# A change to a kernel

A Trainium2 kernel in Tile for eight cores. Each change is traced through the code before it is run; then its result is given, and at the end why.

## The inputs

From the reference program:

~~~python
D_MODEL = 2048
BATCH = 1
SEQ = 256
DEPTH = 1
MEM_LEN = 256
RWKV_HEADS = 16
RWKV_HEAD_DIM = 64
RWKV_WIDTH = RWKV_HEADS * RWKV_HEAD_DIM
ATT_Q_HEADS = 16
ATT_KV_HEADS = 4
ATT_HEAD_DIM = 64
ATT_WIDTH = ATT_Q_HEADS * ATT_HEAD_DIM
ATT_KV_WIDTH = ATT_KV_HEADS * ATT_HEAD_DIM
MIX_WIDTH = RWKV_WIDTH + ATT_WIDTH
WINDOW = 128
BLOCK = 128
DECAY_RANK = 96
ICLR_RANK = 96
VRES_RANK = 64
GATE_RANK = 256
GN_EPS = 64e-5
RWKV_COLS = 3 * RWKV_WIDTH + 2 * DECAY_RANK + 2 * ICLR_RANK + GATE_RANK
IN_COLS = RWKV_COLS + ATT_WIDTH + 2 * ATT_KV_WIDTH
N_BUCKETS = 32
MAX_DISTANCE = 128
XATT_HEADS = 4
XATT_HEAD_DIM = 128
XATT_WIDTH = XATT_HEADS * XATT_HEAD_DIM
N_GROUPS = 4
EXPERTS_PER_GROUP = 8
TOP_K = 2
D_EXPERT = 512
EPS = 1e-6
NEG_INF = -1e30
kernel_name = "hymba_rwkv7_swa_hmoe_encoder"
~~~

The reference program's inputs, by name, type and shape, before any split over the cores:

~~~text
x: bfloat16 [1, 256, 2048]
mem: bfloat16 [1, 256, 2048]
w_in: bfloat16 [1, 2048, 5248]
shift_prev: bfloat16 [1, 3712]
shift_next: bfloat16 [1, 3712]
decay_w0: bfloat16 [1, 2, 1024]
decay_w2: bfloat16 [1, 2, 96, 1024]
iclr_a0: bfloat16 [1, 2, 1024]
iclr_a2: bfloat16 [1, 2, 96, 1024]
gate_w2: bfloat16 [1, 256, 1024]
vres_v0: bfloat16 [0, 1024]
vres_w1: bfloat16 [0, 1024, 64]
vres_w2: bfloat16 [0, 64, 1024]
k_k: bfloat16 [1, 1024]
k_a: bfloat16 [1, 1024]
r_k: bfloat16 [1, 1024]
ln_x_gain: bfloat16 [1, 1024]
ln_x_bias: bfloat16 [1, 1024]
att_sink: bfloat16 [1, 16]
att_out_gain: bfloat16 [1, 1024]
rel_bias_table: bfloat16 [32, 16]
w_out: bfloat16 [1, 2048, 2048]
norm_mix: bfloat16 [1, 2048]
norm_xatt: bfloat16 [1, 2048]
mem_norm: bfloat16 [1, 2048]
xatt_wq: bfloat16 [1, 2048, 512]
xatt_wk: bfloat16 [1, 2048, 512]
xatt_wv: bfloat16 [1, 2048, 512]
xatt_wo: bfloat16 [1, 512, 2048]
norm_moe: bfloat16 [1, 2048]
router_coarse_w: bfloat16 [1, 2048, 4]
router_coarse_b: bfloat16 [1, 4]
router_fine_w: bfloat16 [1, 2048, 32]
router_fine_b: bfloat16 [1, 4, 8]
expert_w_gate: bfloat16 [1, 4, 8, 2048, 512]
expert_w_up: bfloat16 [1, 4, 8, 2048, 512]
expert_w_down: bfloat16 [1, 4, 8, 512, 2048]
final_norm: bfloat16 [2048]
~~~

## The kernel

This version passes the check below. Parts that the changes do not touch are left out, as marked.

~~~python
import math
import ml_dtypes
import numpy as np
import concourse.bass as bass
from concourse import mybir
F = mybir.dt.float32
B = mybir.dt.bfloat16
A = mybir.ActivationFunctionType
ALU = mybir.AluOpType
AX = mybir.AxisListType.X
G8 = [list(range(8))]
LAM = math.exp(-0.5)
EPS = 1e-6
GN_EPS = 64e-5
T = 256
CAP = 64
ALL8 = ("core_a", "core_b", "hbm")
def input_shard_spec():
    last = {2: (None, ALL8), 3: (None, None, ALL8), 4: (None, None, None, ALL8)}
    return {
        "decay_w0": last[3], "decay_w2": last[4], "iclr_a0": last[3], "iclr_a2": last[4],
        "gate_w2": last[3], "k_k": last[2], "k_a": last[2], "r_k": last[2],
# ... lines 23 to 30 left out
def _t5_bucket(rel):
    nb, max_exact = 16, 8
    n = np.abs(rel)
    large = max_exact + (np.log(np.maximum(n, max_exact).astype(np.float32) / max_exact)
                         / math.log(128 / max_exact) * (nb - max_exact)).astype(np.int32)
    large = np.minimum(large, nb - 1)
    return np.where(rel > 0, nb, 0) + np.where(n < max_exact, n, large)
CONST_COLS = ["s0", "i0", "s1", "i1", "m2", "a2", "a4", "a8", "a16", "a32", "a64", "b2", "b4", "b8", "b16", "b32", "b64", "blk"]
def _constants():
    p, q = np.arange(128)[:, None], np.arange(128)[None, :]
    same = lambda m: (p // m) == (q // m)
    c = dict(s0=p < q, i0=p <= q, s1=p > q, i1=p >= q, m2=same(2), blk=same(64))
    for n in (2, 4, 8, 16, 32, 64):
        off = same(2 * n) & ~same(n)
# ... lines 45 to 56 left out
DBG = None
def kernel(tc, ins, outs):
    nc = tc.nc
    from contextlib import ExitStack
    with ExitStack() as st:
        _body(tc, nc, ins, outs[0], st)
def _body(tc, nc, ins, out, st):
    V, S, P, PE, SY = nc.vector, nc.scalar, nc.gpsimd, nc.tensor, nc.sync
    def dbg(name, ap):
        if DBG is not None:
            d = nc.dram_tensor("dbg_" + name, list(ap.shape), ap.dtype)
            DBG[name] = "dbg_" + name
            SY.dma_start(out=d[tuple(slice(None) for _ in ap.shape)], in_=ap)
    pp = st.enter_context(tc.sbuf_pool(name="persist", bufs=1))
    m = st.enter_context(tc.sbuf_pool(name="mid", bufs=1))
    dram = st.enter_context(tc.tile_pool(name="dram", bufs=1, space=bass.MemoryType.DRAM))
    psp = st.enter_context(tc.psum_pool(name="psum", bufs=5))
    psb = st.enter_context(tc.psum_pool(name="psumb", bufs=3))
    def ps(shape=(128, 512), dt=F):
        return psp.tile(list(shape), dt, name="ps", tag="ps")
    def pb(shape=(128, 512), dt=F):
        return psb.tile(list(shape), dt, name="pb", tag="pb")
    def pt(shape, dt, name, pool=None, tag=None):
        return (pool or pp).tile(list(shape), dt, name=name, tag=tag or name)
    def mtile(shape, dt, name, tag=None):
        return m.tile(list(shape), dt, name=name, tag=tag or name)
# ... lines 83 to 90 left out
    W = {}
    W1N = 4
    SLOT = {}
    PIECES = [512 * i for i in range(9)]
    def load_w(pool, tag, kind, e, half):
        t = pool.tile([128, 4096], B, name="w", tag=tag)
        src = {"g": wg, "u": wu, "d": wd}[kind][0, e, 0].rearrange("(p k) c -> p (k c)", p=128)
        for a_, b_ in zip(PIECES[:-1], PIECES[1:]):
            SY.dma_start(out=t[:, a_:b_], in_=src[:, half * 4096 + a_:half * 4096 + b_])
        SLOT[kind, e, half] = (pool, tag)
        W[kind, e, half] = t[:].rearrange("p (k c) -> p k c", k=2 if kind == "d" else 8)
# ... lines 102 to 105 left out
    LR = 3072
# ... lines 107 to 110 left out
    V.memset(rowA[:], 0.0)
    xt = mtile([128, 2, 2048], B, "xt", "E0")
    for t in range(2):
        SY.dma_start(out=xt[:, t, :], in_=ins["x"][0, t * 128:(t + 1) * 128, :])
# ... lines 115 to 121 left out
    P.dma_start(out=cf[:], in_=d_coef[bass.ds(pid_p * 80, 80), :])
    rcol = {}
    nrow = [0]
    def loadrow(q, name, src, n=1):
        i = nrow[0]
        rcol[name] = i
        nrow[0] += n
        q.dma_start(out=rowB[i:i + n, :], in_=src)
# ... lines 130 to 134 left out
    for n in ("k_k", "k_a", "r_k", "ln_x_gain", "ln_x_bias", "att_out_gain"):
        loadrow(P, n, rows(ins[n][:, :]))
    loadrow(P, "nmem", rows(ins["mem_norm"][:, :]), 16)
    loadrow(P, "nx", rows(ins["norm_xatt"][:, :]), 2)
    loadrow(P, "nmoe", rows(ins["norm_moe"][:, :]), 2)
# ... lines 140 to 145 left out
    def load_win(n, gate=None):
        parts = dict(specs)[n]
        tot = sum(x[1] for x in parts)
        t = e.tile([128, 16, tot], B, name="win_" + n)
        if gate is not None:
            P.tensor_copy(t[0:1, 0, 0:1], gate)
        o = 0
        for off, w in parts:
            SY.dma_start(out=t[:, :, o:o + w], in_=win[:, :, bass.ds(off, w)])
            o += w
        wcols[n] = t
# ... lines 157 to 174 left out
    C = {n: cst[:, 128 * i:128 * (i + 1)] for i, n in enumerate(CONST_COLS)}
    C["ident"] = identb[:]
    P.tensor_copy(blkf[:], C["blk"])
    vecA = pt([128, 18], F, "vecA")
    vec = pt([128, 36], F, "vec")
    p_ = ps((128, 18), B)
    PE.transpose(p_[:], rowA[:], identb[0:18, 0:18])
    V.tensor_copy(vecA[:], p_[:])
    def vc(name, j=0, parts=slice(0, 128)):
        i = rcol[name] + j
        return vec[parts, i:i + 1]
    def c0(dst, a, b):
        V.tensor_tensor(dst, a, b, ALU.add)
        V.tensor_scalar(dst, dst, -1.0, 1.0, ALU.mult, ALU.add)
    c0(dv[0:80, 3:4], vecA[0:80, 16:17], vecA[0:80, 17:18])
    def rsqrt(dst, src, scale, bias, tmp, parts=slice(0, 128)):
        S.activation(tmp, src, A.Ln, bias=bias[parts], scale=scale)
        S.activation(dst, tmp, A.Exp, bias=ZB[parts], scale=-0.5)
    def sigmoid_of_negexp(ap, parts=slice(0, 128)):
        S.activation(ap, ap, A.Ln, bias=ONEB[parts], scale=1.0)
        S.activation(ap, ap, A.Exp, bias=ZB[parts], scale=-1.0)
# ... lines 196 to 208 left out
    P.dma_start(out=oh[:], in_=d_onehot[:, :])
    bmv = mtile([128, 3, 512], F, "bmv", "H7")
    P.dma_start(out=bmv[:, 2, :], in_=d_maskvec[:, :].broadcast_to((128, 512)))
    tb = mtile([32, 2], B, "tb")
    P.dma_start(out=tb[:], in_=ins["rel_bias_table"][:, :])
    sk_b = mtile([128, 2], B, "sk_b")
    P.dma_start(out=sk_b[:], in_=ins["att_sink"][:, :].broadcast_to((128, 2)))
    sk = mtile([128, 2], F, "sk")
    P.tensor_copy(sk[:], sk_b[:])
    fnb_b = pt([128, 256], B, "fnb_b", e)
    rb_b = pt([128, 36], B, "rb_b", e)
    P.dma_start(out=fnb_b[:], in_=ins["final_norm"][:].unsqueeze(0).broadcast_to((128, 256)))
    P.dma_start(out=rb_b[:, 0:4], in_=ins["router_coarse_b"][:, :].broadcast_to((128, 4)))
    P.dma_start(out=rb_b[:, 4:36], in_=ins["router_fine_b"][:, :, :].rearrange("o a b -> o (a b)").broadcast_to((128, 32)))
    P.dma_start(out=ohc[:], in_=d_eye8[bass.ds(pid_p, 1), :].broadcast_to((128, 8)))
    P.tensor_copy(fnb[:], fnb_b[:])
    P.tensor_copy(rbias[:], rb_b[:])
    sq = mtile([128, 2048], B, "sq", "H1")[:]
    class Hl(list):
        def at(self, k, a, t=slice(0, 256)):
            return self[k // 8][:, k % 8, a, t]
    def transposed_hilo(src, ncol, name, pt_, ngrp, alloc, sq):
# ... lines 231 to 237 left out
        for k4 in range(4):
            p_ = pt_((128, 4, 256), B)
            banks.append(p_)
            for k in range(4):
                for t in range(2):
                    kk = k4 * 4 + k
                    PE.transpose(p_[:, k, t * 128:(t + 1) * 128], src[:, t, kk * 128:(kk + 1) * 128], C["ident"])
            if k4 % ngrp == ngrp - 1:
                for k in range(4):
                    for j in range(k4 - ngrp + 1, k4 + 1):
                        kk = j * 4 + k
                        last = S.activation(hl.at(kk, 0), banks[j][:, k, :], A.Copy, scale=ncol(kk))
                        V.scalar_tensor_tensor(hl.at(kk, 1), banks[j][:, k, :], ncol(kk), hl.at(kk, 0), ALU.mult, ALU.subtract)
        rsqrt(rstd[:], ss[:], 1.0 / 2048, EPSB, tmp[:])
        return hl, rstd
    def bcast_tok(rstd, name, pt_, pool):
        dg = pt([128, 2, 128], F, name + "_dg", pool)
        for t in range(2):
            V.tensor_scalar(dg[:, t, :], identf[:], rstd[:, t:t + 1], None, ALU.mult)
        p_ = pt_((128, 256))
        PE.matmul(p_[:], onesf[:], dg[:].rearrange("p a b -> p (a b)"), start=True, stop=True)
        r = pt([128, 256], F, name, pool)
        V.tensor_copy(r[:], p_[:])
        return r
# ... lines 262 to 266 left out
    dw, aw, gw = ins["decay_w2"], ins["iclr_a2"], ins["gate_w2"]
    for name, src, n, row0 in (("w0", dw[0, 0], 96, 0), ("w1", dw[0, 1], 96, 96), ("a0", aw[0, 0], 96, 192), ("a1", aw[0, 1], 96, 288), ("g", gw[0], 256, 384)):
        lmap[name] = []
        r = 0
        while r < n:
            R, off = divmod(row0 + r, 80)
            c = min(80 - off, n - r)
            SY.dma_start(out=lw[off:off + c, li, :], in_=src[r:r + c, :])
            lmap[name].append((li, R))
            li += 1
            r += c
    last_mm = [None]
    def proj(n, w, pt_):
        p_ = pt_((128, 256))
        t = wcols[n]
        for n_ in range(16):
            k = (n_ % 4) * 4 + n_ // 4
            PE.matmul(p_[0:w], t[:, k, :], hl.at(k, 0), start=(n_ == 0), stop=False)
            last_mm[0] = PE.matmul(p_[0:w], t[:, k, :], hl.at(k, 1), start=False, stop=(n_ == 15))
        return p_
    rbcs = {}
    def padded(n, w, pt_):
        p_ = proj(n, w, pt_)
        u = pt([w, 258], F, "up_" + n, e)
        P.memset(u[:, 0:1], 0.0)
        P.memset(u[:, 257:258], 0.0)
        if "x" not in rbcs:
            rbcs["x"] = bcast_tok(rstd, "rbc", ps, e)
        V.tensor_tensor(u[:, 1:257], p_[0:w], rbcs["x"][0:w], ALU.mult)
        return u
    def shift(u, w, cc, mp, mn, o):
        V.tensor_scalar(o, u[:, 1:257], cc, None, ALU.mult)
        V.scalar_tensor_tensor(o, u[:, 0:256], mp, o, ALU.mult, ALU.add)
        return V.scalar_tensor_tensor(o, u[:, 2:258], mn, o, ALU.mult, ALU.add)
    def bcast(pairs):
        with tc.collective(replica_groups=G8, shared_outs=[o for o, _, _, _ in pairs], sems=len(pairs)) as cc:
            incs = []
            for (o, i, mode, pat), sem in zip(pairs, cc.sems):
                incs.append(cc.remote_dma_broadcast_einops(o, i, remote_sem=sem, **{mode: pat}))
            for (o, i, mode, pat), sem, inc in zip(pairs, cc.sems, incs):
                cc.wait_inc(sem, inc, acquire=[o])
    with chain():
        hl, rstd = transposed_hilo(xt, lambda k: vecA[:, k:k + 1], "x", ps, 4, lambda i: mtile([128, 8, 2, 256], B, "x_hl", f"E{2 + i}"), sq)
        u = padded("lr", 80, ps)
        lr_mm = last_mm[0]
        s80 = slice(0, 80)
        sl = pt([80, 256], F, "s_lr", e)
        lr_shift = shift(u, 80, dv[0:80, 3:4], vecA[0:80, 16:17], vecA[0:80, 17:18], sl[:])
# ... lines 315 to 326 left out
    with chain(), tc.issue_after(lr_mm.ins), tc.issue_after(lrs_done.ins):
        uk = padded("k", 128, ps)
        with tc.issue_after(last_mm[0].ins):
            p_ = ps((128, 36), B)
            PE.transpose(p_[:], rowB[:], identb[0:36, 0:36])
            V.tensor_copy(vec[:], p_[:])
            c0(dv[:, 0:1], vc("mup0"), vc("mun0"))
            c0(dv[:, 1:2], vc("mup1"), vc("mun1"))
            c0(dv[:, 2:3], vc("mup2"), vc("mun2"))
            V.tensor_scalar(dv[:, 4:6], vec[:, rcol["w0"]:rcol["w0"] + 2], -1.0, None, ALU.mult)
            V.tensor_scalar(dv[:, 6:8], vec[:, rcol["a0"]:rcol["a0"] + 2], -1.0, None, ALU.mult)
            V.tensor_scalar(dv[:, 8:9], vc("k_a"), -1.0, 1.0, ALU.mult, ALU.add)
        shift(uk, 128, dv[:, 1:2], vc("mup1"), vc("mun1"), kc)
        ur = padded("r", 128, ps)
        shift(ur, 128, dv[:, 0:1], vc("mup0"), vc("mun0"), rc)
    with tc.issue_after(lrs_done.ins):
# ... lines 343 to 345 left out
        for h in range(2):
            p_ = pb()
            PE.matmul(p_[:], tb[:, h:h + 1].broadcast_to((32, 128)), oh[:], start=True, stop=True)
            bv = bmv[:, h, :]
            V.tensor_tensor(bv, p_[:], bmv[:, 2, :], ALU.add)
            dsc = dram.tile([128, 512], F, name=f"dsc{h}")
            P.dma_start(out=dsc[:], in_=bv)
            for qb in range(2):
                P.dma_start(out=bias[:, h, qb, :], in_=bass.AP(tensor=dsc[:].tensor, offset=255 - 128 * qb, ap=[[511, 128], [1, 256]]))
    mt = mtile([128, 2, 2048], B, "mt", "E0")
    P.tensor_copy(mt[0:1, 0, 0:1], lrg[0:1, 0, 0, 0:1])
    P.tensor_copy(mt[0:1, 1, 0:1], lrg[0:1, 0, 0, 0:1])
    for t in range(2):
        SY.dma_start(out=mt[:, t, :], in_=ins["mem"][0, t * 128:(t + 1) * 128, :])
    wkv = mtile([128, 2, 16, 128], B, "wkv", "E1")
    wk, wv = wkv[:, 0], wkv[:, 1]
    for t in (wk, wv):
        P.tensor_copy(t[0:1, 0, 0:1], lrg[0:1, 0, 0, 0:1])
    SY.dma_start(out=wk, in_=ins["xatt_wk"][0].rearrange("(k p) c -> p k c", p=128))
    SY.dma_start(out=wv, in_=ins["xatt_wv"][0].rearrange("(k p) c -> p k c", p=128))
    wout = mtile([128, 16, 256], B, "wout", "H3")
    P.tensor_copy(wout[0:1, 0, 0:1], lrg[0:1, 0, 0, 0:1])
# ... lines 368 to 374 left out
    with chain():
        def lowrank(name):
            p_ = ps((128, 256))
            seg = lmap[name]
            for j, (i, R) in enumerate(seg):
                for a in range(2):
                    last_mm[0] = PE.matmul(p_[:], lw[:, i, :], lrg[:, R, a, :], start=(j == 0 and a == 0), stop=(j == len(seg) - 1 and a == 1))
            return p_
# ... lines 383 to 387 left out
        OA = mtile([128, 2, 256], F, "OA")
        OB = mtile([128, 2, 256], F, "OB")
        GB = mtile([128, 2, 256], F, "GB")
# ... lines 391 to 419 left out
        cm = mtile([128, 4], F, "cm")
        tot = mtile([128, 4], F, "tot")
        z4 = lambda t_: t_.rearrange("p (z j) -> p z j", z=2)
        V.tensor_copy(z4(cm[:]), cs4[:, :, :, 63])
        V.tensor_copy(z4(tot[:]), cs4[:, :, :, 127])
        V.tensor_tensor(cs4, cs4, z4(cm[:]).unsqueeze(3).broadcast_to((128, 2, 2, 128)), ALU.subtract)
        V.tensor_tensor(csx4, cs4, sigz, ALU.subtract)
        ex = mtile([128, 6, 256], F, "ex", "H4")
        fx = lambda t_: t_.rearrange("p a b -> p (a b)")
        S.activation(fx(ex[:, 0:3, :]), fx(X4[:, 0:3, :]), A.Exp, bias=ZB, scale=-LAM)
        S.activation(fx(ex[:, 3:6, :]), fx(X4[:, 1:4, :]), A.Exp, bias=ZB, scale=LAM)
        EX = [(ex[:, 0, :], ex[:, 1, :], ex[:, 3, :]), (ex[:, 5, :], ex[:, 4, :], ex[:, 2, :])]
        ssc = mtile([128, 2], F, "ssc")
        t4 = mtile([128, 2], F, "t4")
        V.tensor_tensor(t4[:, 0:1], tot[:, 0:1], cm[:, 0:1], ALU.subtract)
        V.tensor_tensor(t4[:, 0:1], t4[:, 0:1], cm[:, 1:2], ALU.add)
        V.tensor_tensor(t4[:, 1:2], tot[:, 2:3], cm[:, 2:3], ALU.subtract)
        V.tensor_tensor(t4[:, 1:2], t4[:, 1:2], cm[:, 3:4], ALU.add)
        S.activation(ssc[:], t4[:], A.Exp, bias=ZB, scale=-LAM)
        ARBK = mtile([128, 2, 2, 2, 2, 128], F, "ARBK", "H2")
        AR, BK = ARBK[:, 0], ARBK[:, 1]
        j2 = lambda ap: ap.rearrange("p (j t) -> p j t", j=2)
        for z in range(2):
            P.tensor_tensor(kd[:, z, :], aa[:, z, :], kka[:, 0, :], ALU.mult)
            P.tensor_tensor(kd[:, z, :], kd[:, z, :], kka[:, 1, :], ALU.add)
            V.tensor_tensor(bz[:, z, :], aa[:, z, :], kkn, ALU.mult)
            V.scalar_tensor_tensor(AR[:, z, :, 0, :], j2(kkn), -1.0, j2(EX[z][0]), ALU.mult, ALU.mult)
            V.tensor_tensor(AR[:, z, :, 1, :], j2(rc), j2(EX[z][1]), ALU.mult)
            V.tensor_tensor(BK[:, z, :, 0, :], j2(bz[:, z, :]), j2(EX[z][2]), ALU.mult)
            bk_op = V.tensor_tensor(BK[:, z, :, 1, :], j2(kd[:, z, :]), j2(EX[z][2]), ALU.mult)
        P.tensor_tensor(kb, kd[:, 0, :], kd[:, 1, :], ALU.add)
        V.scalar_tensor_tensor(kb, kb, vc("r_k"), rc, ALU.mult, ALU.mult)
        with tc.issue_after(bk_op.ins):
            V.tensor_tensor(kva, p_kv[:], rbcs["x"][:], ALU.mult)
            V.tensor_tensor(qa, p_q[:], rbcs["x"][:], ALU.mult)
            uv = pt([128, 258], F, "up_v", e)
            P.memset(uv[:, 0:1], 0.0)
            P.memset(uv[:, 257:258], 0.0)
            V.tensor_tensor(uv[:, 1:257], p_v[:], rbcs["x"][:], ALU.mult)
            shift(uv, 128, dv[:, 2:3], vc("mup2"), vc("mun2"), vcn)
        SY.dma_start(out=kdup[64:128, :], in_=kva[0:64, :])
        ep.__exit__(None, None, None)
        w1 = st.enter_context(tc.sbuf_pool(name="w1", bufs=W1N, reuse_waits="tile"))
        mT = w1.tile([128, 4096], B, name="mT", tag="w")[:].rearrange("p (k t) -> p k t", k=16)
        ORDER = [(kd_, ee, half) for half in range(2) for kd_, ee in (("g", 0), ("g", 1), ("u", 0), ("u", 1))]
        ORDER += [("d", 0, 0), ("d", 0, 1), ("d", 1, 0), ("d", 1, 1), ("g", 2, 0), ("g", 3, 0), ("g", 2, 1), ("g", 3, 1)]
        for x_ in ORDER[:W1N - 1]:
            load_w(w1, "w", *x_)
        M3 = [mtile([128, 4, 3, 128], F, f"M3_{z}", f"H{z}") for z in range(2)]
        HL = mtile([128, 2, 8, 128], B, "HL")
        hi, lo = HL[:, 0], HL[:, 1]
        T3 = mtile([128, 3, 8, 128], B, "T3", "H4")
        TT, TM, Wt = T3[:, 0], T3[:, 1], T3[:, 2]
        def bmask(n, k=4):
            return C[n].unsqueeze(1).broadcast_to((128, k, 128))
        for z in range(2):
            s_, i_ = C[f"s{z}"], C[f"i{z}"]
            si = cst[:, 256 * z:256 * z + 256]
            for j in range(2):
                for h in range(2):
                    u_ = z * 4 + j * 2 + h
                    p_ = ps()
                    hs = slice(64 * h, 64 * h + 64)
                    rhs = AR[hs, z, j].rearrange("p a t -> p (a t)")
                    PE.matmul(p_[:, 0:256], BK[hs, z, j, 0, :], rhs, start=True, stop=True)
                    PE.matmul(p_[:, 256:512], BK[hs, z, j, 1, :], rhs, start=True, stop=True)
                    V.tensor_tensor(hi[:, u_, :], p_[:, 0:128], s_, ALU.mult)
                    V.tensor_tensor(M3[z][:, u_ % 4, 0, :], p_[:, 128:256], i_, ALU.mult)
                    m12 = M3[z][:, u_ % 4, 1:3, :].rearrange("p a t -> p (a t)")
                    S.copy(m12, p_[:, 256:512])
                    P.tensor_tensor(m12, m12, si, ALU.mult)
                    V.tensor_tensor(lo[:, u_, :], p_[:, 0:128], hi[:, u_, :], ALU.subtract)
            us = slice(4 * z, 4 * z + 4)
            P.tensor_tensor(lo[:, us, :], lo[:, us, :], bmask(f"s{z}"), ALU.mult)
        def batch4(g, fn, n=128, dt=F):
            p_ = ps((128, 4, n), dt)
            for i in range(4):
                fn(p_[:, i, :], 4 * g + i)
            return p_
        for g in range(2):
            us = slice(4 * g, 4 * g + 4)
            V.tensor_tensor(TT[:, us, :], hi[:, us, :], bmask("m2"), ALU.mult)
            V.tensor_tensor(TT[:, us, :], TT[:, us, :], bmask("ident"), ALU.add)
            p_ = batch4(g, lambda o, u_: PE.transpose(o, TT[:, u_, :], C["ident"]), dt=B)
            S.copy(TM[:, us, :], p_[:])
        for s_ in (2, 4, 8, 16, 32, 64):
            nb = 64 // s_
            half = lambda ap, b: ap.rearrange("p (n two s) -> p n two s", two=2, s=s_)[:, :, b, :]
            for g in range(2):
                us = slice(4 * g, 4 * g + 4)
                mcol, tcol = (0, 1) if g == 0 else (1, 0)
                last = s_ == 64
                pa = batch4(g, lambda o, u_: PE.matmul(o, hi[:, u_, :], TM[:, u_, :], start=True, stop=True))
                V.tensor_tensor(Wt[:, us, :], pa[:], bmask(("a" if g == 0 else "b") + str(s_)), ALU.mult)
                def upT(o, u_):
                    PE.matmul(o, C["ident"], half(TT[:, u_, :], tcol), start=True, stop=False)
                    PE.matmul(o, Wt[:, u_, :], half(TT[:, u_, :], tcol), start=False, stop=True)
                def upM(o, u_):
                    PE.matmul(o, C["ident"], half(TM[:, u_, :], mcol), start=True, stop=False)
                    PE.matmul(o, TT[:, u_, :], half(Wt[:, u_, :], mcol), start=False, stop=True)
                ev = lambda t_, col: t_[:, us, :].rearrange("p u (n two s) -> p u n two s", two=2, s=s_)[:, :, :, col, :]
                pq = ps((128, 2, 4, 64))
                if not last:
                    for i in range(4):
                        upM(pq[:, 1, i, :], 4 * g + i)
                for i in range(4):
                    upT(pq[:, 0, i, :], 4 * g + i)
                if not last:
                    S.copy(ev(TM, mcol), pq[:, 1].rearrange("p u (n s) -> p u n s", s=s_))
                (V.tensor_copy if last and g else S.copy)(ev(TT, tcol), pq[:, 0].rearrange("p u (n s) -> p u n s", s=s_))
    F5 = mtile([128, 2048], F, "F5", "H5")
    BKt = F5[:, 0:512].rearrange("p (a b c) -> p a b c", a=2, b=2)
    Vt = F5[:, 512:768].rearrange("p (j c) -> p j c", j=2)
    SA = F5[:, 768:1280].rearrange("p (u c) -> p u c", u=8)
    st1 = F5[:, 1280:1536].rearrange("p (z h c) -> p z h c", z=2, h=2)
    rf = [F5[:, 1536 + 256 * i:1792 + 256 * i].rearrange("p (u c) -> p u c", u=4) for i in range(2)]
    P.memset(st1, 0.0)
    with chain():
        p_ = ps((128, 2, 128))
        for j in range(2):
            PE.transpose(p_[:, j, :], vcn[:, j * 128:(j + 1) * 128], identf[:])
        S.copy(Vt, p_[:])
        p_ = ps((128, 4, 128))
        for z in range(2):
            for i in range(2):
                PE.transpose(p_[:, 2 * z + i, :], BK[:, z, z, i, :], identf[:])
        S.copy(BKt.rearrange("p a b c -> p (a b) c"), p_[:])
    p_ = pb((128, 256))
    PE.matmul(p_[:], blkf[:], kb, start=True, stop=True)
    V.tensor_tensor(bon, p_[:], vcn, ALU.mult)
    p_ = pb((128, 256))
    for j, (i, R) in enumerate(lmap["g"]):
        for a in range(2):
            PE.matmul(p_[:], lw[:, i, :], lrg[:, R, a, :], start=(j == 0 and a == 0), stop=(j == len(lmap["g"]) - 1 and a == 1))
    V.scalar_tensor_tensor(bon, bon, vc("ln_x_bias"), p_[:], ALU.add, ALU.mult)
    S.activation(gg, p_[:], A.Copy, scale=vc("ln_x_gain"))
    P.tensor_copy(kdup[0:64, :], kva[0:64, :])
    vA = mtile([128, 2, 64], F, "vA")
    p_ = pb((128, 2, 64))
    for t in range(2):
        PE.transpose(p_[:, t, :], kva[64:128, t * 128:(t + 1) * 128], identf[64:128, 64:128])
    S.copy(vA[:], p_[:])
    mx = mtile([128, 16], F, "mx")
    for h in range(2):
        p_ = pb()
        for qb in range(2):
            PE.matmul(p_[:, qb * 256:(qb + 1) * 256], qa[64 * h:64 * h + 64, qb * 128:(qb + 1) * 128], kdup[64 * h:64 * h + 64, :], start=True, stop=True)
        V.scalar_tensor_tensor(sc[:, 2 * h:2 * h + 2, :].rearrange("p a b -> p (a b)"), p_[:], 0.125, bias[:, h].rearrange("p a b -> p (a b)"), ALU.mult, ALU.add)
    V.tensor_reduce(mx[:, 0:4], sc, AX, ALU.max)
    for h in range(2):
        V.tensor_scalar(mx[:, 4 + 2 * h:6 + 2 * h], mx[:, 2 * h:2 * h + 2], sk[:, h:h + 1], -1.0, ALU.max, ALU.mult)
    for i in range(4):
        S.activation(sc[:, i, :], sc[:, i, :], A.Exp, bias=mx[:, 4 + i:5 + i], scale=1.0, accum_out=mx[:, 8 + i:9 + i])
    for i in range(4):
        S.activation(mx[:, 12 + i:13 + i], sk[:, i // 2:i // 2 + 1], A.Exp, bias=mx[:, 4 + i:5 + i], scale=1.0)
    V.tensor_tensor(mx[:, 8:12], mx[:, 8:12], mx[:, 12:16], ALU.add)
    V.reciprocal(mx[:, 8:12], mx[:, 8:12])
    pT = mtile([128, 4, 2, 128], F, "pT", "H7")
    for i in range(4):
        V.tensor_scalar(sc[:, i, :], sc[:, i, :], mx[:, 8 + i:9 + i], None, ALU.mult)
    for i2 in range(2):
        p_ = pb((128, 4, 128))
        for i in range(2):
            for kb_ in range(2):
                PE.transpose(p_[:, 2 * i + kb_, :], sc[:, 2 * i2 + i, kb_ * 128:(kb_ + 1) * 128], identf[:])
        S.copy(pT[:, 2 * i2:2 * i2 + 2].rearrange("p a b c -> p (a b) c"), p_[:])
    p_ya = pb((128, 256))
    for h in range(2):
        for qb in range(2):
            for kb_ in range(2):
                PE.matmul(p_ya[64 * h:64 * h + 64, qb * 128:(qb + 1) * 128], vA[:, kb_, :], pT[:, 2 * h + qb, kb_, :], start=(kb_ == 0), stop=(kb_ == 1))
    yg = mtile([128, 256], F, "yg")
    S.activation(yg[:], p_ya[:], A.Square, bias=ZB)
    p_ = pb((128, 256))
    PE.matmul(p_[0:1], onesf[:, 0:1], yg[:], start=True, stop=True)
    ssa = mtile([1, 256], F, "ssa")
    S.copy(ssa[:], p_[0:1])
    V.tensor_scalar(yg[:], p_ya[:], vc("att_out_gain"), None, ALU.mult)
    yas = mtile([128, 2, 256], B, "yas")
    V.tensor_copy(yas[:, 0, :], yg[:])
    V.tensor_sub(yas[:, 1, :], yg[:], yas[:, 0, :])
    yag = pt([128, 8, 512], B, "yag", tag="g8")
    ssag = mtile([8, 256], F, "ssag")
    bcast([(yag[:], yas[:].rearrange("p a b -> p (a b)"), "repeat", "R p f -> S p R f"),
           (ssag[:], ssa[:], "repeat", "R p f -> S (R p) f")])
    dbg("ya", yg[:])
    sqm_ = mtile([128, 2048], B, "sqm_", "E3")
    mss = mtile([128, 8], F, "mss")
    mrstd = mtile([128, 2], F, "mrstd")
    mtmp = mtile([128, 2], F, "mtmp")
    for i in range(8):
        S.activation(sqm_[:, 0:512], mt[:, i // 4, 512 * (i % 4):512 * (i % 4) + 512], A.Square, bias=ZB, accum_out=mss[:, i:i + 1])
    V.tensor_reduce(mrstd[:], mss[:].rearrange("p (t i) -> p t i", t=2), AX, ALU.add)
    rsqrt(mrstd[:], mrstd[:], 1.0 / 2048, EPSB, mtmp[:])
    for k4 in range(4):
        p_ = pb((128, 4, 256), B)
        for k in range(4):
            for t in range(2):
                kk = k4 * 4 + k
                PE.transpose(p_[:, k, t * 128:(t + 1) * 128], mt[:, t, kk * 128:(kk + 1) * 128], C["ident"])
        for i in range(2):
            S.copy(mT[:, 4 * k4 + 2 * i:4 * k4 + 2 * i + 2, :], p_[:, 2 * i:2 * i + 2, :])
    whl = []
    i0 = rcol["nmem"]
    for n_, w_ in enumerate((wk, wv)):
        mf = mtile([128, 16, 128], F, f"mf{n_}", "E0")
        hl_ = mtile([128, 2, 16, 128], B, f"whl{n_}", f"E{2 + n_}")
        whl.append(hl_)
        for q_ in range(4):
            ks = slice(4 * q_, 4 * q_ + 4)
            P.tensor_tensor(mf[:, ks, :], w_[:, ks, :], vec[:, i0 + 4 * q_:i0 + 4 * q_ + 4].unsqueeze(2).broadcast_to((128, 4, 128)), ALU.mult)
            P.tensor_copy(hl_[:, 0, ks, :], mf[:, ks, :])
            P.tensor_tensor(hl_[:, 1, ks, :], mf[:, ks, :], hl_[:, 0, ks, :], ALU.subtract)
    first = [0, 1, 6, 7]
    second = [2, 3, 4, 5]
    def unit(u_):
        return u_ // 4, (u_ // 2) % 2, u_ % 2
    with chain():
        for ph, units in enumerate((first, second)):
            p_r = ps((128, 4, 64))
            for i, u_ in enumerate(units):
                z, j, h = unit(u_)
                PE.matmul(p_r[:, i, :], M3[z][:, u_ % 4, 1, :], Vt[:, j, 64 * h:64 * h + 64], start=(i == 0), stop=(ph == 0 and i == 3), skip_group_check=True)
            if ph == 1:
                for i, u_ in enumerate(units):
                    z, j, h = unit(u_)
                    PE.matmul(p_r[:, i, :], AR[:, z, j, 0, :], st1[:, z, h, :], start=False, stop=(i == 3), skip_group_check=True)
            rbf = mtile([128, 4, 64], B, f"rbf{ph}")
            S.copy(rbf[:], p_r[:])
            V.tensor_copy(rf[ph], p_r[:])
            p_x = ps((128, 4, 64))
            for i, u_ in enumerate(units):
                PE.matmul(p_x[:, i, :], TT[:, u_, :], rbf[:, i, :], start=True, stop=True)
            xb = mtile([128, 4, 64], B, f"xb{ph}")
            S.copy(xb[:], p_x[:])
            V.tensor_tensor(rf[ph], rf[ph], xb[:], ALU.subtract)
            p_a = ps((128, 4, 64))
            for i, u_ in enumerate(units):
                PE.matmul(p_a[:, i, :], hi[:, u_, :], xb[:, i, :], start=True, stop=False)
                PE.matmul(p_a[:, i, :], lo[:, u_, :], xb[:, i, :], start=False, stop=True)
            rr = mtile([128, 4, 64], B, f"rr{ph}")
            V.tensor_tensor(rr[:], p_a[:], rf[ph], ALU.add)
            p_c = ps((128, 4, 64))
            for i, u_ in enumerate(units):
                PE.matmul(p_c[:, i, :], TT[:, u_, :], rr[:, i, :], start=True, stop=True)
            for k2 in range(2):
                uu = units[2 * k2]
                V.tensor_tensor(SA[:, uu:uu + 2, :], p_c[:, 2 * k2:2 * k2 + 2, :], xb[:, 2 * k2:2 * k2 + 2, :], ALU.add)
            if ph == 0:
                p_s = ps((128, 2, 128))
                for z in range(2):
                    uu = 0 if z == 0 else 6
                    PE.matmul(p_s[:, z, :], BKt[:, z, 1, :], Vt[:, z, :], start=True, stop=False)
                    PE.matmul(p_s[:, z, :], BKt[:, z, 0, :], SA[:, uu:uu + 2, :].rearrange("p a b -> p (a b)"), start=False, stop=True)
                for z in range(2):
                    for h in range(2):
                        hs = slice(64 * h, 64 * h + 64)
                        (V.tensor_scalar if h else (lambda o_, i_, s_, *_: S.activation(o_, i_, A.Copy, scale=s_)))(
                            st1[hs, z, h, :], p_s[hs, z, 64 * h:64 * h + 64], ssc[hs, z:z + 1], None, ALU.mult)
        p_y = [ps((128, 128)) for _ in range(2)]
        ops = []
        for j in range(2):
            for h in range(2):
                o_ = p_y[j][64 * h:64 * h + 64, :]
                hv = slice(64 * h, 64 * h + 64)
                zf, zs = (0, 1) if j == 0 else (1, 0)
                uf, us_ = zf * 4 + j * 2 + h, zs * 4 + j * 2 + h
                ops.append((0, o_, Vt[:, j, hv], M3[zf][:, uf % 4, 2, :]))
                ops.append((1, o_, Vt[:, j, hv], M3[zs][:, us_ % 4, 2, :]))
                ops.append((2, o_, SA[:, uf, :], M3[zf][:, uf % 4, 0, :]))
                ops.append((3, o_, st1[:, zs, h, :], AR[:, zs, j, 1, :]))
                ops.append((4, o_, SA[:, us_, :], M3[zs][:, us_ % 4, 0, :]))
        for n_, o_, l_, r_ in sorted(ops, key=lambda x: x[0]):
            y_mm = PE.matmul(o_, l_, r_, start=(n_ == 0), stop=(n_ == 4), skip_group_check=True)
        OA2 = mtile([128, 2, 256], F, "OA2", "OA")
        OB2 = mtile([128, 2, 256], F, "OB2", "OB")
        y, y2, mu, var = OA2[:, 0], OA2[:, 1], OB2[:, 0], OB2[:, 1]
        for j in range(2):
            V.tensor_copy(y[:, j * 128:(j + 1) * 128], p_y[j][:])
            S.activation(y2[:, j * 128:(j + 1) * 128], p_y[j][:], A.Square, bias=ZB)
        dbg("y", y)
        p_m = ps((128, 256))
        PE.matmul(p_m[:], blkf[:], y, start=True, stop=True)
        p_v = ps((128, 256))
        PE.matmul(p_v[:], blkf[:], y2, start=True, stop=True)
        S.activation(mu, p_m[:], A.Square, bias=ZB, scale=1.0 / 64)
        V.scalar_tensor_tensor(y, p_m[:], -1.0 / 64, y, ALU.mult, ALU.add)
        V.scalar_tensor_tensor(var, p_v[:], 1.0 / 64, mu, ALU.mult, ALU.subtract)
        V.tensor_scalar(var, var, 0.0, None, ALU.max)
        V.tensor_tensor(y, y, gg, ALU.mult)
        rsqrt(var, var, 1.0, GNB, var)
        V.tensor_tensor(y, y, var, ALU.mult)
        V.tensor_tensor(y, y, bon, ALU.add)
        yrs = mtile([128, 2, 256], B, "yrs")
        V.tensor_copy(yrs[:, 0, :], y)
        yrs_op = V.tensor_sub(yrs[:, 1, :], y, yrs[:, 0, :])
        dbg("yr", y)
    with tc.issue_after(y_mm.ins), tc.issue_after(yrs_op.ins):
        p_ = pb((128, 256))
        PE.matmul(p_[:], onesf[0:8, :], ssag[:], start=True, stop=True)
        abc = mtile([128, 256], F, "abc")
        rsqrt(abc[:], p_[:], 1.0 / 1024, EPSB, abc[:])
        for mi in range(2):
            p_a = pb((128, 256))
            for k in range(8):
                for a in range(2):
                    PE.matmul(p_a[:], wout[:, 8 + k, mi * 128:(mi + 1) * 128], yag[:, k, a * 256:(a + 1) * 256], start=(k == 0 and a == 0), stop=(k == 7 and a == 1))
            V.tensor_tensor(h1[:, mi, :], p_a[:], abc[:], ALU.mult)
            p_x = pb((128, 256), B)
            for t in range(2):
                PE.transpose(p_x[:, t * 128:(t + 1) * 128], xme[:, t, mi * 128:(mi + 1) * 128], C["ident"])
            V.tensor_tensor(h1[:, mi, :], h1[:, mi, :], p_x[:], ALU.add)
        mbc = bcast_tok(mrstd, "mbc", pb, m)
        p_ = pb((128, 256))
        for k in range(16):
            for i in range(2):
                PE.matmul(p_[:], whl[0][:, i, k, :], mT[:, k, :], start=(k == 0 and i == 0), stop=(k == 15 and i == 1))
        V.tensor_tensor(kT[:], p_[:], mbc[:], ALU.mult)
        for t in range(2):
            p_ = pb((128, 128))
            for k in range(16):
                for i in range(2):
                    PE.matmul(p_[:], mT[:, k, t * 128:(t + 1) * 128], whl[1][:, i, k, :], start=(k == 0 and i == 0), stop=(k == 15 and i == 1))
            S.activation(vX[:, t, :], p_[:], A.Copy, scale=mrstd[:, t:t + 1])
        load_w(w1, "w", *ORDER[W1N - 1])
        for i, x_ in enumerate(ORDER[W1N:W1N + 4]):
            load_w(m, f"E{i}", *x_)
    yrg = pt([128, 8, 512], B, "yrg", tag="g8")
    bcast([(yrg[:], yrs[:].rearrange("p a b -> p (a b)"), "repeat", "R p f -> S p R f")])
    with chain():
        for mi in range(2):
            p_r = ps((128, 256))
            for k in range(8):
                for a in range(2):
                    PE.matmul(p_r[:], wout[:, k, mi * 128:(mi + 1) * 128], yrg[:, k, a * 256:(a + 1) * 256], start=(k == 0 and a == 0), stop=(k == 7 and a == 1))
            V.tensor_tensor(h1[:, mi, :], h1[:, mi, :], p_r[:], ALU.add)
        dbg("h1", h1[:])
    for x_, tag in zip(ORDER[W1N + 4:], ("H0", "H1", "H2", "H4", "H5", "H3")):
        load_w(m, tag, *x_)
    late_prio = chain()
    late_prio.__enter__()
    lp = st.enter_context(tc.sbuf_pool(name="late", bufs=1, reuse_waits="tile"))
    def lt(shape, dt, name, tag=None):
        return lp.tile(list(shape), dt, name=name, tag=tag or name)
    LOC = dict(tmpx=(m, "OA"), sqm=(m, "OA"), sqh=(m, "OB"), SelF=(m, "OB"), hq=(m, "GB"), hm=(m, "GB"), lgg=(m, "lw"),
               eg=(m, "cst"), qp=(m, "H7"), Y=(m, "H7"), qg=(m, "HL"), Yg1=(m, "HL"), og=(pp, "xc"), Yg0=(pp, "xc"),
               Xs=(m, "H6"), og_=(m, "H6"), H=(pp, "g8"), SelT=(pp, "g8"), o=(pp, "wq"), hh=(pp, "wo"))
    def lt(shape, dt, name):
        pool, tag = LOC.get(name, (lp, name))
        return pool.tile(list(shape), dt, name=name, tag=tag)
    hq = lt([128, 2, 2, 256], B, "hq")
    tmpx = lt([128, 2, 256], F, "tmpx")
    for mi in range(2):
        V.tensor_scalar(tmpx[:, mi, :], h1[:, mi, :], vc("nx", mi), None, ALU.mult)
        S.activation(hq[:, mi, 0, :], h1[:, mi, :], A.Copy, scale=vc("nx", mi))
        V.tensor_sub(hq[:, mi, 1, :], tmpx[:, mi, :], hq[:, mi, 0, :])
    sqh = lt([128, 2, 256], F, "sqh")
    S.activation(fl(sqh), fl(h1), A.Square, bias=ZB)
    p_ss = ps((128, 256))
    for mi in range(2):
        PE.matmul(p_ss[0:1], onesf[:, 0:1], sqh[:, mi, :], start=(mi == 0), stop=(mi == 1))
    ssh = lt([1, 256], F, "ssh")
    S.copy(ssh[:], p_ss[0:1])
    qp = lt([128, 4, 256], F, "qp")
    for h in range(4):
        p_ = ps((128, 256))
        for mi in range(2):
            for a in range(2):
                PE.matmul(p_[:], wq[:, mi, h * 128:(h + 1) * 128], hq[:, mi, a, :], start=(mi == 0 and a == 0), stop=(mi == 1 and a == 1))
        (S.copy if h % 2 else V.tensor_copy)(qp[:, h, :], p_[:])
    qg = lt([128, 8, 128], F, "qg")
# ... lines 791 to 802 left out
    V.tensor_tensor(rx[:, 4:5], rx[:, 4:5], rx[:, 5:6], ALU.add)
    V.tensor_tensor(rx[:, 5:6], rx[:, 1:2], rx[:, 0:1], ALU.subtract)
    V.scalar_tensor_tensor(rx[:, 5:6], rx[:, 5:6], rx[:, 4:5], rx[:, 0:1], ALU.mult, ALU.add)
    V.tensor_scalar(rx[:, 5:6], rx[:, 5:6], 128 ** -0.5, None, ALU.mult)
# ... lines 807 to 823 left out
    S.copy(os_[:, 0, :], p_o[:])
    V.tensor_tensor(os_[:, 1, :], p_o[:], os_[:, 0, :], ALU.subtract)
    og = lt([128, 8, 2, 128], B, "og")
    bcast([(og[:].rearrange("p r a t -> p r (a t)"), os_[:].rearrange("p a t -> p (a t)"), "repeat", "R p f -> S p R f")])
# ... lines 828 to 837 left out
    for mi in range(2):
        S.activation(hm[:, mi, 0, :], h2[:, mi, :], A.Copy, scale=vc("nmoe", mi))
        V.scalar_tensor_tensor(hm[:, mi, 1, :], h2[:, mi, :], vc("nmoe", mi), hm[:, mi, 0, :], ALU.mult, ALU.subtract)
    S.activation(fl(sqm), fl(h2), A.Square, bias=ZB)
    p_t = ps((128, 2, 256), B)
# ... lines 843 to 857 left out
    H = lt([128, 2, 8, 256], B, "H")
# ... lines 859 to 865 left out
    rsqrt(rt[:], lg[:, :, 36], 1.0 / 2048, EPSB, rtt[:])
    b3 = lambda ap, n: ap.unsqueeze(2).broadcast_to((128, 2, n))
    V.tensor_tensor(lg[:, :, 0:36], lg[:, :, 0:36], b3(rt[:], 36), ALU.mult)
    V.tensor_tensor(lg[:, :, 0:36], lg[:, :, 0:36], rbias[:].unsqueeze(1).broadcast_to((128, 2, 36)), ALU.add)
    dbg("lg", lg[:])
    sm = lt([128, 2, 12], F, "sm")
    cg = lt([128, 2, 4], F, "cg")
    ce = lt([128, 2, 4], F, "ce")
    V.tensor_reduce(sm[:, :, 0], lg[:, :, 0:4], AX, ALU.max)
    V.tensor_tensor(ce[:], lg[:, :, 0:4], b3(sm[:, :, 0], 4), ALU.subtract)
    V.tensor_scalar(cg[:], ce[:], 0.0, None, ALU.is_ge)
    S.activation(ce[:], ce[:], A.Exp, bias=ZB)
    V.tensor_reduce(sm[:, :, 1], ce[:], AX, ALU.add)
    V.reciprocal(sm[:, :, 1], sm[:, :, 1])
    fm = lt([128, 2, 4, 8], F, "fm")
    V.tensor_tensor(fm[:], lg[:, :, 4:36].rearrange("p t (g e) -> p t g e", g=4), cg[:].unsqueeze(3).broadcast_to((128, 2, 4, 8)), ALU.mult)
    fs = lt([128, 2, 8], F, "fs")
    V.tensor_reduce(fs[:], fm[:].rearrange("p t g e -> p t e g"), AX, ALU.add)
# ... lines 884 to 890 left out
    V.tensor_tensor(o2[:], f2_[:], b3(sm[:, :, 3], 8), ALU.is_ge)
    V.tensor_tensor(sm[:, :, 4], sm[:, :, 3], sm[:, :, 2], ALU.subtract)
    S.activation(sm[:, :, 4], sm[:, :, 4], A.Exp, bias=ZB)
    V.tensor_scalar(sm[:, :, 5], sm[:, :, 4], 1.0, None, ALU.add)
# ... lines 895 to 904 left out
    indb = lt([128, 2, 32], B, "indb")
    V.tensor_tensor(ind[:], cg[:].unsqueeze(3).broadcast_to((128, 2, 4, 8)), sel[:].unsqueeze(2).broadcast_to((128, 2, 4, 8)), ALU.mult)
    V.tensor_copy(indb[:], ind[:].rearrange("p t g e -> p t (g e)"))
    oneb = lt([128, 128], B, "oneb")
# ... lines 909 to 914 left out
    P.iota(gofs[:], [[CAP, 4]], base=0, channel_multiplier=0, allow_small_or_imprecise_dtypes=True)
    V.tensor_tensor(fm[:], p_[:].rearrange("p t (g e) -> p t g e", g=4), gofs[:].unsqueeze(1).unsqueeze(3).broadcast_to((128, 2, 4, 8)), ALU.add)
    V.tensor_tensor(fm[:], fm[:], ind[:], ALU.mult)
    slot = lt([128, 2, 8], F, "slot")
# ... lines 919 to 924 left out
    sc_ = lt([128, 2], F, "sc_")
    ohb = ohc[:].unsqueeze(1).broadcast_to((128, 2, 8))
    V.tensor_tensor(f2_[:], slot[:], ohb, ALU.mult)
    V.tensor_reduce(sc_[:], f2_[:], AX, ALU.add)
# ... lines 929 to 960 left out
    Y = lt([128, 2, 2048], B, "Y")
    eg_ = lt([128, 2, 512], F, "eg")
    hh_ = lt([128, 2, 512], B, "hh")
    for a in range(2):
        p_g, p_u = ps(), ps()
        def gu(nm, p_, k):
            for b in range(2):
                PE.matmul(p_[64 * b:64 * b + 64, :], Xs[:, k, a, 64 * b:64 * b + 64], W[nm, 2 * a + b, k // 8][:, k % 8, :], start=(k == 0), stop=(k == 15), skip_group_check=True)
        if a == 0:
# ... lines 970 to 972 left out
            NEXT = [x_ for x_ in ORDER[14:]] + [("u", 2, 0), ("u", 3, 0), ("u", 2, 1), ("u", 3, 1), ("d", 2, 0), ("d", 3, 0), ("d", 2, 1), ("d", 3, 1)]
            for x_, old in zip(NEXT, ORDER[:8]):
                load_w(*SLOT[old], *x_)
        else:
            for nm, p_ in (("g", p_g), ("u", p_u)):
# ... lines 978 to 995 left out
        if a == 0:
            for x_, old in zip(NEXT[8:], ORDER[8:]):
                load_w(*SLOT[old], *x_)
    SelT = lt([128, 2, 8, 256], B, "SelT")
    for e4 in range(2):
        p4 = [ps((128, 2, 256)) for _ in range(2)]
        for ei in range(4):
            ee = e4 * 4 + ei
            for t in range(2):
                PE.matmul(p4[ei // 2][:, ei % 2, t * 128:(t + 1) * 128], slb[:, t, ee:ee + 1].broadcast_to((128, 128)), C["ident"], start=True, stop=True)
        for hf in range(2):
            ee = e4 * 4 + hf * 2
# ... lines 1008 to 1036 left out
    for t in range(2):
        for q_ in range(2):
            v_ = og_[:, t, 4 * q_:4 * q_ + 4].rearrange("p r f -> p (r f)")
            if q_:
                S.activation(v_, v_, A.Copy, scale=fr[:, t:t + 1])
            else:
                V.tensor_scalar(v_, v_, fr[:, t:t + 1], None, ALU.mult)
            SY.dma_start(out=out[0, t * 128:(t + 1) * 128, 1024 * q_:1024 * q_ + 1024], in_=v_)
    late_prio.__exit__(None, None, None)
~~~

## The check

Each version is built for the chip and then run in the instruction-level simulator with its race detector on. The run must end, and the outputs must be finite and agree with the reference within bounds. A version can fail by a data race, a semaphore race, a deadlock, NaN or inf, wrong values, a read of memory that it has not written, or a refusal by the build. The simulator fills memory that was never written with NaN and refuses most reads of bytes that still belong to an earlier tile. Tile gives a tile its slot at its first write; tiles of one tag take their slots in the order in which the code first writes them, while other ready work may be reordered; a deadlock over slots is found when the kernel is built. The race detector takes semaphore waits and drains, with what follows from them, as order. Queue order serves between TensorE's matmuls and transposes, except in the row-tile case below; on another engine it does not order a compute instruction's write after an earlier compute instruction's read, whatever the distance. It also counts as data races, when nothing orders them, two engines on one PSUM bank and 32-partition quadrant, reads included; two matmuls from different row tiles of one tiling mode into one bank and quadrant; and two Pool instructions in which different Q7 cores both read or both write the same 16 partitions, the cores being counted from each operand's start partition. A wait on an engine's compute instruction covers its earlier compute instructions. Most reads of SBUF or PSUM bytes last written under another tensor's name are refused, padding included.

## Change 1, to the kernel above

~~~diff
--- before.py
+++ after.py
@@ -463,7 +463,7 @@
         mT = w1.tile([128, 4096], B, name="mT", tag="w")[:].rearrange("p (k t) -> p k t", k=16)
         ORDER = [(kd_, ee, half) for half in range(2) for kd_, ee in (("g", 0), ("g", 1), ("u", 0), ("u", 1))]
         ORDER += [("d", 0, 0), ("d", 0, 1), ("d", 1, 0), ("d", 1, 1), ("g", 2, 0), ("g", 3, 0), ("g", 2, 1), ("g", 3, 1)]
-        for x_ in ORDER[:W1N - 1]:
+        for x_ in ORDER[:W1N - 2]:
             load_w(w1, "w", *x_)
         M3 = [mtile([128, 4, 3, 128], F, f"M3_{z}", f"H{z}") for z in range(2)]
         HL = mtile([128, 2, 8, 128], B, "HL")
@@ -527,6 +527,17 @@
                 if not last:
                     S.copy(ev(TM, mcol), pq[:, 1].rearrange("p u (n s) -> p u n s", s=s_))
                 (V.tensor_copy if last and g else S.copy)(ev(TT, tcol), pq[:, 0].rearrange("p u (n s) -> p u n s", s=s_))
+    whl = []
+    mf = w1.tile([128, 4096], B, name="mf", tag="w")[:].bitcast(F).rearrange("p (k c) -> p k c", k=16)
+    i0 = rcol["nmem"]
+    for n_, w_ in enumerate((wk, wv)):
+        hl_ = mtile([128, 2, 16, 128], B, f"whl{n_}", f"E{2 + n_}")
+        whl.append(hl_)
+        for q_ in range(8):
+            ks = slice(2 * q_, 2 * q_ + 2)
+            P.tensor_tensor(mf[:, ks, :], w_[:, ks, :], vec[:, i0 + 2 * q_:i0 + 2 * q_ + 2].unsqueeze(2).broadcast_to((128, 2, 128)), ALU.mult)
+            P.tensor_copy(hl_[:, 0, ks, :], mf[:, ks, :])
+            P.tensor_tensor(hl_[:, 1, ks, :], mf[:, ks, :], hl_[:, 0, ks, :], ALU.subtract)
     F5 = mtile([128, 2048], F, "F5", "H5")
     BKt = F5[:, 0:512].rearrange("p (a b c) -> p a b c", a=2, b=2)
     Vt = F5[:, 512:768].rearrange("p (j c) -> p j c", j=2)
@@ -619,17 +630,6 @@
                 PE.transpose(p_[:, k, t * 128:(t + 1) * 128], mt[:, t, kk * 128:(kk + 1) * 128], C["ident"])
         for i in range(2):
             S.copy(mT[:, 4 * k4 + 2 * i:4 * k4 + 2 * i + 2, :], p_[:, 2 * i:2 * i + 2, :])
-    whl = []
-    i0 = rcol["nmem"]
-    for n_, w_ in enumerate((wk, wv)):
-        mf = mtile([128, 16, 128], F, f"mf{n_}", "E0")
-        hl_ = mtile([128, 2, 16, 128], B, f"whl{n_}", f"E{2 + n_}")
-        whl.append(hl_)
-        for q_ in range(4):
-            ks = slice(4 * q_, 4 * q_ + 4)
-            P.tensor_tensor(mf[:, ks, :], w_[:, ks, :], vec[:, i0 + 4 * q_:i0 + 4 * q_ + 4].unsqueeze(2).broadcast_to((128, 4, 128)), ALU.mult)
-            P.tensor_copy(hl_[:, 0, ks, :], mf[:, ks, :])
-            P.tensor_tensor(hl_[:, 1, ks, :], mf[:, ks, :], hl_[:, 0, ks, :], ALU.subtract)
     first = [0, 1, 6, 7]
     second = [2, 3, 4, 5]
     def unit(u_):
@@ -741,7 +741,8 @@
                 for i in range(2):
                     PE.matmul(p_[:], mT[:, k, t * 128:(t + 1) * 128], whl[1][:, i, k, :], start=(k == 0 and i == 0), stop=(k == 15 and i == 1))
             S.activation(vX[:, t, :], p_[:], A.Copy, scale=mrstd[:, t:t + 1])
-        load_w(w1, "w", *ORDER[W1N - 1])
+        for x_ in ORDER[W1N - 2:W1N]:
+            load_w(w1, "w", *x_)
         for i, x_ in enumerate(ORDER[W1N:W1N + 4]):
             load_w(m, f"E{i}", *x_)
     yrg = pt([128, 8, 512], B, "yrg", tag="g8")
~~~

### Trace

1. The diff, hunk by hunk.
 - Hunk 1: the early loop runs over `ORDER[:W1N - 2]`, so two expert pieces load early instead of three. Pool `w1`, tag `"w"`, 4 slots.
 - Hunk 2: `mf` becomes one `w1` tile, tag `"w"`, `[128, 4096]` bf16 viewed as fp32 `[128, 16, 128]`. The block that builds `whl0` (tag `E2`) and `whl1` (tag `E3`) now stands before `F5`, in 8 trips of 2 k-rows per weight.
 - Hunk 3: the old block is removed. It stood after the `mT` copies, with `mf0`/`mf1` on tag `E0`.
 - Hunk 4: after the `vX` activations, `ORDER[2]` and `ORDER[3]` are loaded into `w1` instead of `ORDER[3]` alone.

2. Hunk 1: are four slots of `"w"` enough? The first writes in code order are g0 half 0, g1 half 0, then `mf` (first Pool `tensor_tensor`), then `mT` (`S.copy(mT[:, ...])`, far below the `mT` tile() call). That fills the 4 slots. The fifth and sixth tiles are `("u",0,0)` and `("u",1,0)`; one needs a released `mf`, the other a released `mT`. `mf` ends with the last Pool subtract, and `mT` ends with the `vX` matmuls, both earlier in the code than the loads. Taken alone, this tag makes no cycle.

3. Hunk 1 and `SLOT`: do the later reloads still match? `load_w` records `(pool, tag)` only. `ORDER[:4]` all get `(w1, "w")` and `ORDER[4:8]` get `E0` to `E3`, as before. `NEXT` zipped with `ORDER[:8]` therefore sends the same four pieces to `w1`. The mapping is unchanged.

4. Hunk 2, shape of `mf`: 4096 bf16 is 8192 bytes, which is 2048 fp32, which is 16 x 128. Trip q_=0 takes ks 0:2, trip 3 takes 6:8, trip 7 takes 14:16. The gain slice is `vec[:, i0+2q : i0+2q+2]`, unsqueezed and broadcast to `(128, 2, 128)`, equal to the other operands. All 16 k-rows are written before any read of the same rows. The operands are SBUF and the engine is Pool, so no PSUM is touched.

5. Hunk 2, inputs: `wk`/`wv` are written by `SY.dma_start(out=wk, ...)` above, and `vec` by `V.tensor_copy(vec[:], p_[:])` in the earlier chain, including the `nmem` columns. Both writers come earlier in the code under those names. Second use of `mf` (n_=1, rows 0:2) overwrites rows read by the n_=0 subtract. Both accesses are to one tile, so Tile records the write-after-read. All start at partition 0, so each Q7 core stays on its own 16 partitions.

6. Hunk 2, tags `E2` and `E3`: who holds these slots before and after? Pool `m` has `bufs=1`, so each tag has one slot. Before: `x_hl` with `lambda i: mtile(..., f"E{2 + i}")`, whose readers are the projections. The projections include those whose results `p_kv`, `p_q`, `p_v` are consumed well above the new block; some of their lines are left out. The earlier side of the move gives `whl0` and `whl1` a slot once these matmuls are done.

7. The later side of `E3`: there is another printed user, `sqm_ = mtile([128, 2048], B, "sqm_", "E3")`, written by `S.activation(sqm_[:, 0:512], mt[...], A.Square, ..., accum_out=mss[:, i:i + 1])`. In the old text this came before the `whl` block, so the order on `E3` was `x_hl`, `sqm_`, `whl1`, then the `E3` expert piece. In the new text `whl1` is first written above `F5`, and `sqm_` is first written below it, so the order becomes `x_hl`, `whl1`, `sqm_`. The question is whether `whl1` can be released before `sqm_` must be written.

8. The release of `whl1` depends on all its accessors. The last ones are `PE.matmul(p_[:], mT[:, k, ...], whl[1][:, i, k, :], ...)`, in the `vX` loop, inside `with tc.issue_after(y_mm.ins), tc.issue_after(yrs_op.ins)`. So the first square of `mem` must follow all 64 of those matmuls (2 t x 16 k x 2 i). The output of `sqm_` is scratch, but it still needs the slot.

9. What do those matmuls need? Their operands are `mT`, written by `S.copy`, and `whl1`. Neither comes from `mss`. The data operands alone do not close a cycle, so the PSUM tile has to be followed.

10. The `vX` output is `p_ = pb((128, 128))`, tag `pb`, 3 slots. In that block the `pb` tiles in code order are: one for `abc`; `p_a`, `p_x` for mi=0; `p_a`, `p_x` for mi=1; the one inside `bcast_tok(mrstd, "mbc", pb, m)`; one for `kT`; then two for `vX`. Tiles of one tag are first written in code order. So the `vX` tiles may only be written after the `mbc` tile has been first written.

11. The `mbc` tile is written by `PE.matmul(p_[:], onesf[:], dg...)`. `dg` comes from `V.tensor_scalar(dg[:, t, :], identf[:], rstd[:, t:t + 1], ...)` with `rstd` = `mrstd`. `mrstd` comes from `V.tensor_reduce(mrstd[:], mss...)` and `rsqrt`. `mss` comes from the eight activations that write `sqm_`.

12. The chain closes: `sqm_` waits for `whl1`'s release; that waits for the `vX` matmuls; these wait for the `mbc` tile's first write; this waits for `mrstd`, which waits for `sqm_`. Could reordering escape it? Scheduling by priority cannot, since each edge is a slot order or a data dependence. Could `sqm_` take `E3` before `whl1`? That would reverse the code order of first writes on one tag.

13. A second edge gives the same cycle without the order of the first writes being stretched: `S.activation(vX[:, t, :], p_[:], A.Copy, scale=mrstd[:, t:t + 1])` and `V.tensor_tensor(kT[:], p_[:], mbc[:], ...)` both hold `pb` slots until `mrstd` exists. This blocks `pb` tiles but does not itself hold `whl1`, so the `mbc` ordering in step 10 is the deciding edge.

14. Does `E2` have the same fault? Its printed users are `x_hl`, `whl0`, the later `load_w(m, "E2", ...)` and the reload through `SLOT` in the expert loop, with no scratch between. It closes. `E0` now goes from `mt` directly to the loaded piece, after the `mt` transposes and squares. That is in order too, though the squares are themselves stuck through step 12.

15. Hunk 4: the loads of `ORDER[2:4]` follow the `vX` readers of `mT` in the code. `W["u", ...]` is read only in the expert loop below, after these writes, so the order is right.

16. Weighing. Widths, sources and the `w1` slots hold. The fault is the single slot of `E3`: the moved `whl1` takes it ahead of `sqm_`, while its last readers sit behind the `mbc` tile that needs the sums computed with `sqm_`. That holds on every schedule, and a slot deadlock is found when the kernel is built, before any value is compared. The forecast is a deadlock.

Verdict before the run: it deadlocks (chance of passing: 4 in 100).

### Result

The version deadlocked.

~~~text
concourse.bass_interp.DeadlockException: Deadlock detected!
Tile w_1585 (needed by I-1586, InstDMACopy from kernel.py::99) is waiting for a slot of tag 'E0' of pool 'mid' (bufs=1); all of that tag's slots are held by mt_477.
Tile w_1603 (needed by I-1604, InstDMACopy from kernel.py::99) is waiting for a slot of tag 'E2' of pool 'mid' (bufs=1); all of that tag's slots are held by whl0_1077.
Tile sqm__1225 (needed by I-1229, InstActivation from kernel.py::622) is waiting for a slot of tag 'E3' of pool 'mid' (bufs=1); all of that tag's slots are held by whl1_1102.
Tile w_2147 (needed by I-2148, InstDMACopy from kernel.py::99) is waiting for a slot of tag 'E1' of pool 'mid' (bufs=1); all of that tag's slots are held by w_1594.
Tile w_1576 (needed by I-1577, InstDMACopy from kernel.py::99) is waiting for a slot of tag 'w' (without tag= or offset=, a tile's tag is its name) of pool 'w1' (bufs=4); all of that tag's slots are held by mT_689, w_1567, w_690, w_699.
Tile w_2226 (needed by I-2227, InstDMACopy from kernel.py::99) is waiting for a slot of tag 'H0' of pool 'mid' (bufs=1); all of that tag's slots are held by w_1662.
Tile w_2235 (needed by I-2236, InstDMACopy from kernel.py::99) is waiting for a slot of tag 'H1' of pool 'mid' (bufs=1); all of that tag's slots are held by w_1671.
If the tiles on a line above must be live at the same time, raise bufs= for their tag or give some of them another tag.
Core 0, ins I-1230, InstActivation from kernel.py::622 deadlocked waiting for instruction I-1229, InstActivation from kernel.py::622 to complete in instruction I-1230
Core 0, ins I-1231, InstActivation from kernel.py::622 deadlocked waiting for instruction I-1230, InstActivation from kernel.py::622 to complete in instruction I-1231
Core 0, ins I-1237, InstTensorReduce from kernel.py::623 deadlocked waiting for instruction I-1236, InstActivation from kernel.py::622 to complete in instruction I-1237
[cut]
~~~

## Trying a fix

Step 12 found this fault: `sqm__1225`, needed by I-1229, waits for the single slot of `E3`, held by `whl1_1102`. The scratch needs a slot outside that cycle; `yg` has 1024 bytes, exactly the 512 bf16 columns used, and ends at the `yas` subtraction.

~~~diff
--- before.py
+++ after.py
@@ -615,5 +615,5 @@
            (ssag[:], ssa[:], "repeat", "R p f -> S (R p) f")])
     dbg("ya", yg[:])
-    sqm_ = mtile([128, 2048], B, "sqm_", "E3")
+    sqm_ = mtile([128, 512], B, "sqm_", "yg")
     mss = mtile([128, 8], F, "mss")
     mrstd = mtile([128, 2], F, "mrstd")
~~~

The squares now wait only for `yg`, whose readers stand before them and need neither `mrstd` nor `whl1`, so `mbc` can be written and `E3` drains. 256 fp32 and 512 bf16 are both 1024 bytes, so no space is added. The risk is another user of tag `yg` in a left-out line, or a hidden fault from the earlier Pool work and the `w1` order. The message shows `mf` already released its slot, which makes a pass likely. Chance of passing: 88 in 100.

The patched version passed the check.

The run confirms that the cycle is gone; the patched version was not run on a chip. The patch cures the fault and keeps the whole change, but the squares can no longer overlap the steps that still use `yg`. "The squares now wait only for `yg`" is false: they also read `mt`. "Needs a slot outside that cycle" is too strong: the squares placed above the moved block could keep `E3`.

## Why change 1 failed

The rule that decides the case comes from the check's text: a tile takes its slot at its first write, and tiles of one tag are first written in the order of the code. Before the change that order protected these lines: the scratch of the squares stood ahead of `whl1` on the one slot of `E3`, and its only users, the squares, needed nothing from `whl1`.

On a chip. The build stops while the instructions are being ordered, so no program exists and nothing reaches a chip.

The trace in hindsight. Step 7 decided it by seeing the order on `E3` turn to `whl1` before `sqm_`; steps 10 to 12 closed the circle through the `mbc` tile.

Step 13 is false in "A second edge gives the same cycle": the `kT` tile and the two `vX` tiles are three, and `pb` has three slots, so their waiting for `mrstd` alone keeps no `vX` matmul from running. Its own last sentence takes the claim back.

Step 2's view of tag `w` fits the print, where two of the four holders are the early pieces, one is `mT` and one, `w_1567`, is a later piece in the slot that `mf` had released. Step 6 rested partly on left-out lines for the readers of `x_hl`. The patched version passed with the rest of the change in place.

To carry over. When a block that first writes a tile of a one-slot tag is moved earlier, list every other tile of that tag it now precedes, and check that its last users, including the order in which the tiles they write take their slots, need nothing computed from those tiles or by the instructions that write them.
